# A change to a kernel

A Trainium2 kernel in raw Bass. Each change is traced through the code before it is run; then its result is given, and at the end why.

## The inputs

From the reference program:

~~~python
D_MODEL = 1024
BATCH = 1
SEQ = 2048
DEPTH = 2
HEAD_DIM = 64
Q_BLOCK = 128
EPS = 1e-6
A_HEADS = 8
A_GROUPS = ((128, 1), (512, 4), (2048, 16))
A_WIDTH = A_HEADS * HEAD_DIM
B_HEADS = 8
B_WIDTH = B_HEADS * HEAD_DIM
B_KV_DIM = HEAD_DIM
IDX_HEADS = 8
IDX_DIM = 32
IDX_TOPK = 256
C_HEADS = 16
C_WIDTH = C_HEADS * HEAD_DIM
EVEN_WIDTH = A_WIDTH + B_WIDTH
EVEN_SPLITS = (A_WIDTH, A_WIDTH, A_WIDTH, A_WIDTH,
               B_WIDTH, B_KV_DIM, B_KV_DIM, B_WIDTH,
               IDX_HEADS * IDX_DIM, IDX_DIM, IDX_HEADS)
ODD_SPLITS = (C_WIDTH, C_WIDTH, C_WIDTH, C_WIDTH, C_HEADS)
kernel_name = "hybrid_dilated_dsa_fox_block"
_drawn_inputs = setup_inputs
def setup_inputs(seed: int = 0) -> dict:
    key = jax.random.key(seed)
    ks = jax.random.split(key, 16)
    n_even = (DEPTH + 1) // 2
    n_odd = DEPTH // 2
    even_in = sum(EVEN_SPLITS)
    odd_in = sum(ODD_SPLITS)
    def gain(k, *shape):
        return 1.0 + 0.02 * jax.random.normal(k, shape, jnp.float32)
    def dense(k, *shape):
        return jax.random.normal(k, shape, jnp.float32) * (shape[-2] ** -0.5)
    return {
        "x": jax.random.normal(ks[0], (BATCH, SEQ, D_MODEL), jnp.float32),
        "even_norm": gain(ks[1], n_even, D_MODEL),
        "even_w_in": dense(ks[2], n_even, D_MODEL, even_in),
        "even_q_norm_a": gain(ks[3], n_even, HEAD_DIM),
        "even_k_norm_a": gain(ks[4], n_even, HEAD_DIM),
        "even_q_norm_b": gain(ks[5], n_even, HEAD_DIM),
        "even_k_norm_b": gain(ks[6], n_even, HEAD_DIM),
        "even_k_norm_idx": gain(ks[7], n_even, IDX_DIM),
        "even_w_out": dense(ks[8], n_even, EVEN_WIDTH, D_MODEL),
        "odd_norm": gain(ks[9], n_odd, D_MODEL),
        "odd_w_in": dense(ks[10], n_odd, D_MODEL, odd_in),
        "odd_b_forget": 3.0 + 0.5 * jax.random.normal(ks[11], (n_odd, C_HEADS), jnp.float32),
        "odd_q_norm": gain(ks[12], n_odd, HEAD_DIM),
        "odd_k_norm": gain(ks[13], n_odd, HEAD_DIM),
        "odd_w_out": dense(ks[14], n_odd, C_WIDTH, D_MODEL),
    }
def setup_inputs(seed=0):
    import zlib
    import numpy as np
    out = dict(_drawn_inputs(seed))
    spreads = {}
    factors = {'even_q_norm_a': 8.0,
     'even_k_norm_a': 8.0,
     'even_q_norm_b': 8.0,
     'even_k_norm_b': 8.0,
     'odd_norm': 8.0,
     'odd_q_norm': 8.0,
     'odd_k_norm': 8.0}
    for name, (base, spread) in spreads.items():
        noise = np.random.default_rng([zlib.crc32(name.encode()), seed]).standard_normal(out[name].shape)
        drawn = base * np.exp(spread * noise) if base else spread * noise
        out[name] = __import__('jax').numpy.asarray(drawn.astype(out[name].dtype))
    for name, factor in factors.items():
        out[name] = (out[name] * factor).astype(out[name].dtype)
    return out
~~~

## The kernel

This version passes the check below. Parts that the changes do not touch are left out, as marked.

~~~python
from contextlib import ExitStack
import numpy as np
import concourse.bass as bass
from concourse import mybir
F32 = mybir.dt.float32
F32R = mybir.dt.float32r
BF16 = mybir.dt.bfloat16
I32 = mybir.dt.int32
ALU = mybir.AluOpType
ACT = mybir.ActivationFunctionType
AX = mybir.AxisListType.X
P = 128
T = 2048
D = 1024
KC = D // P
NT = T // P
TG = 512
NG = T // TG
HD = 64
# ... lines 20 to 23 left out
IDX_H = 8
# ... lines 25 to 27 left out
C_H = 16
# ... lines 29 to 49 left out
    def sb(self, name, shape, dt=F32, side="left"):
        return self.ctx.enter_context(self.nc.sbuf_tensor(self.prefix + name, shape, dt, side=side))
    def ps(self, name, shape, dt=F32):
        return self.ctx.enter_context(self.nc.psum_tensor(self.prefix + "ps_" + name, shape, dt))
    def sem(self, name):
        self.sems.append(self.ctx.enter_context(self.nc.semaphore(self.prefix + name)))
        return self.sems[-1]
    def kept(self, name, uses):
        sem, at = self.of_dmas[name]
        self.of_dmas[name] = (sem, at + 16 * uses)
        return sem, at
    def block(self):
        return self.blocks.enter_context(self.nc.Block())
def f32(ap):
    return ap.bitcast(F32)
def stand_alone(eng, passed):
    eng.sem_inc(passed, 1)
# ... lines 67 to 73 left out
    ident, ident_b, causal, mean_head, mean_mix, eps = consts
    with Names(nc, "const_") as n:
        filled, done = n.sem("filled"), n.sem("done")
        block = n.block()
# ... lines 78 to 105 left out
        gain_in, summed, rooted = n.sem("gain_in"), n.sem("summed"), n.sem("rooted")
        x_in = [n.sem(f"x_in{i}") for i in range(SLOTS)]
        inverted, normed, transposed = n.sem("inverted"), n.sem("normed"), n.sem("transposed")
        hi_done, lo_done = n.sem("hi_done"), n.sem("lo_done")
        block = n.block()
        @block.sync
        def _(sp):
            sp.dma_start(g[:, :], gain.broadcast_to((P, D))).then_inc(gain_in, 16)
            def turn(t0, count):
                for b in range(count):
                    t = t0 + b
                    sp.wait_ge(transposed, t + 1)
                    sp.dma_start(xt[b][:, :], x[bass.ds(t * P, P), :]).then_inc(x_in[b], 16)
            turns(sp, NT, turn)
# ... lines 120 to 160 left out
class Projection:
    def __init__(self, n, w, c0, count, xh, xl):
        self.w, self.c0, self.count, self.xh, self.xl = w, c0, count, xh, xl
# ... lines 164 to 166 left out
        self.bank = [n.ps(f"bank{i}", [P, TG]) for i in range(NG)]
# ... lines 168 to 189 left out
    def group(self, pe, c, b, g):
# ... lines 191 to 194 left out
        for k in range(KC):
            for m, (w, x) in enumerate(passes):
                last = pe.matmul(self.bank[g][:, :], w[:, k, :], x[:, k, g * TG:(g + 1) * TG],
# ... lines 198 to 201 left out
def lagged(count, first, second):
    steps = [(b, g) for b in range(count) for g in range(NG)]
# ... lines 204 to 208 left out
def project_norm(nc, name, w, c0, count, xh, xl, mean, eps, gains, out, wi=None):
    with Names(nc, name) as n:
# ... lines 211 to 214 left out
        squared, averaged, inverted = n.sem("squared"), n.sem("averaged"), n.sem("inverted")
        rooted, hi_done = n.sem("rooted"), n.sem("hi_done")
        lo_done, hi_out, lo_out, wi_done = n.sem("lo_done"), [n.sem(f"hi_out{i}") for i in range(2)], [n.sem(f"lo_out{i}") for i in range(2)], n.sem("wi_done")
        block = n.block()
        @block.gpsimd
        def _(pool):
            pj.weights(pool)
# ... lines 222 to 224 left out
            def turn(c, k):
                def average(b, g):
                    s = (c + b) * NG + g
                    pe.wait_ge(squared, s + 1)
                    pe.wait_ge(rooted, s + 1)
                    pe.matmul(ms[g % 2][:, :], mean[:, :], sq[g % 2][:, :], start=True, stop=True).then_inc(averaged, 1)
                lagged(k, lambda b, g: pj.group(pe, c, b, g), average)
# ... lines 232 to 294 left out
def project_value(nc, name, w, c0, count, xh, xl, ident, out):
    with Names(nc, name) as n:
# ... lines 297 to 299 left out
        turned, stored, v_out = n.sem("turned"), n.sem("stored"), [n.sem(f"v_out{i}") for i in range(2)]
        block = n.block()
        @block.gpsimd
        def _(pool):
            pj.weights(pool)
        @block.tensor
        def _(pe):
            pj.start(pe)
            pe.sem_inc(turned, 2)
            def turn(c, k):
                def back(b, g):
# ... lines 311 to 313 left out
                    for u in range(TG // P):
                        last = pe.transpose(tp[g % 2][:, u * P:(u + 1) * P], vt[g % 2][:, u * P:(u + 1) * P], ident[:, :])
# ... lines 316 to 321 left out
            def turn(c, k):
                for b in range(k):
                    for g in range(NG):
                        s = (c + b) * NG + g
                        act.wait_ge(pj.multiplied, s + 1 + pj.START)
                        act.wait_ge(turned, s + 1)
                        act.activation(vt[g % 2][:, :], pj.bank[g][:, :], ACT.Copy).then_inc(pj.bank_free, 1)
# ... lines 329 to 332 left out
            def turn(c, k):
                for b in range(k):
                    for g in range(NG):
                        s = (c + b) * NG + g
                        dve.wait_ge(turned, s + 1 + 2)
                        dve.wait_ge(v_out[g % 2], stores(c + b, g) + 16)
                        dve.tensor_copy(vo[g % 2][:, :], tp[g % 2][:, :]).then_inc(stored, 1)
# ... lines 340 to 344 left out
            def turn(c, k):
                for b in range(k):
                    for g in range(NG):
                        s = (c + b) * NG + g
                        sp.wait_ge(stored, s + 1 + 2)
                        sp.dma_start(out[g * TG:(g + 1) * TG, bass.ds((c + b) * P, P)].rearrange(
                            "(u p) c -> p u c", p=P), vo[g % 2][:, :].rearrange("p (u c) -> p u c", c=P)).then_inc(v_out[g % 2], 16)
# ... lines 352 to 359 left out
        block = n.block()
        @block.gpsimd
        def _(pool):
            pj.weights(pool)
        @block.tensor
        def _(pe):
            pj.start(pe)
            def turn(c, k):
                for b in range(k):
                    for g in range(NG):
                        pj.group(pe, c, b, g)
            turns(pe, count, turn)
# ... lines 372 to 374 left out
            def turn(c, k):
                for b in range(k):
                    for g in range(NG):
                        s = (c + b) * NG + g
                        act.wait_ge(pj.multiplied, s + 1 + pj.START)
                        act.wait_ge(z_out[g % 2], stores(c + b, g) + 16)
                        act.activation(z[g % 2][:, :], pj.bank[g][:, :], ACT.Silu).then_inc(pj.bank_free, 1)
# ... lines 382 to 386 left out
            def turn(c, k):
                for b in range(k):
                    for g in range(NG):
                        s = (c + b) * NG + g
                        sp.wait_ge(pj.bank_free, s + 1 + NG)
                        sp.dma_start(out[bass.ds((c + b) * P, P), g * TG:(g + 1) * TG], z[g % 2][:, :]).then_inc(z_out[g % 2], 16)
# ... lines 393 to 400 left out
        block = n.block()
        @block.gpsimd
        def _(pool):
            pj.weights(pool)
        @block.tensor
        def _(pe):
            pj.start(pe)
            def turn(c, k):
                for b in range(k):
                    for g in range(NG):
                        pj.group(pe, c, b, g)
            turns(pe, count, turn)
# ... lines 413 to 455 left out
def project_forget(nc, name, w, c0, xh, xl, b_forget, out):
    with Names(nc, name) as n:
        pj = Projection(n, w, c0, 1, xh, xl)
        f, e, m = (n.sb(a, [C_H, T]) for a in "fem")
        bias, one = n.sb("bias", [C_H, 1]), n.sb("one", [C_H, 1])
        b_in, ready, f_done, e_done, m_done, c_out = (n.sem(a) for a in ("b_in", "ready", "f_done", "e_done", "m_done", "c_out"))
        block = n.block()
        @block.gpsimd
        def _(pool):
            pj.weights(pool)
        @block.tensor
        def _(pe):
            pj.start(pe)
            for g in range(NG):
                pj.group(pe, 0, 0, g)
        @block.scalar
        def _(act):
# ... lines 473 to 475 left out
            for g in range(NG):
                act.wait_ge(pj.multiplied, g + 1 + pj.START)
                act.activation(f[:, g * TG:(g + 1) * TG], pj.bank[g][0:C_H, :], ACT.Identity,
                               bias=bias[:, :]).then_inc(f_done, 1)
# ... lines 480 to 486 left out
        def _(dve):
# ... lines 488 to 494 left out
            dve.tensor_scalar(e[:, :], m[:, :], 0.0, None, ALU.mult).then_inc(m_done, 1)
            dve.wait_ge(m_done, 3)
            dve.tensor_tensor_scan(f[:, :], m[:, :], e[:, :], 0.0, ALU.add, ALU.add).then_inc(m_done, 1)
        @block.sync
        def _(sp):
            sp.dma_start(bias[:, :], b_forget).then_inc(b_in, 16)
            sp.wait_ge(m_done, 4)
            sp.dma_start(out, f[:, :]).then_inc(c_out, 16)
            sp.wait_ge(c_out, 16)
def tile_keys(i):
    return (i + 1) * P
def packed(i, first=0):
# ... lines 507 to 513 stand in the diff
    row0 = E_MIX * P + HD
    with Names(nc, "index_") as n:
# ... lines 516 to 525 stand in the diff
        rectified = n.sem("rectified")
        added = n.sem("added")
        block = n.block()
        @block.sync
        def _(sp):
            for row, half in ((0, 0), (32, 0), (64, 1), (96, 1)):
                sp.dma_start(f32(keys[row:row + IDX_D, :]), norms[half, row0:row0 + IDX_D, :]).then_inc(k_in, 16)
            def turn(h, k):
                for b in range(k):
                    sp.wait_ge(q_free, h + b + 1)
                    for row, half in ((0, 0), (32, 1), (64, 0), (96, 1)):
                        sp.dma_start(f32(q[b][row:row + IDX_D, :]), qi[half, bass.ds((h + b) * IDX_D, IDX_D), :]).then_inc(q_in[b], 16)
            turns(sp, IDX_H, turn)
        @block.gpsimd
        def _(pool):
            pool.memset(scores[:, :], 0.0).then_inc(cleared, 1)
            pool.wait_ge(cleared, 1)
            for i in PICKED:
                d = scores[:, packed(i + 1, FIRST_PICKED) - P:packed(i + 1, FIRST_PICKED)]
                pool.affine_select(out=d, in_=d, compare_op=ALU.is_ge, fill=NEG, base=0, pattern=[[-1, P]],
                                   channel_multiplier=1).then_inc(cleared, 1)
# ... lines 547 to 556 stand in the diff
                    pe.wait_ge(q_in[b], h * 32 + 64)
                    for m, (i, c, width) in enumerate(parts):
                        at = b * NP + m
                        pe.wait_ge(rectified, h * NP + at + 1)
                        for x in range(0, width, TG):
                            y = min(x + TG, width)
                            last = pe.matmul(s_ps[at % 2][:, x:y],
                                             q[b][:, i * P:(i + 1) * P], keys[:, c + x:c + y], start=True, stop=True)
                        last.then_inc(scored, 1)
                    pe.wait_ge(scored, (h + b + 1) * NP)
                    pe.sem_inc(q_free, 1)
            turns(pe, IDX_H, turn)
        @block.scalar
        def _(act):
            act.sem_inc(rectified, 2)
            def turn(h, k):
                for b in range(k):
                    for m, (i, c, width) in enumerate(parts):
                        at = b * NP + m
                        act.wait_ge(scored, h * NP + at + 1)
                        act.wait_ge(added, h * NP + at + 1)
                        act.activation(r[at % 2][:, 0:width], s_ps[at % 2][:, 0:width], ACT.Relu).then_inc(rectified, 1)
            turns(act, IDX_H, turn)
# ... lines 580 to 588 stand in the diff
                    for m, (i, c, width) in enumerate(parts):
                        at = b * NP + m
                        dve.wait_ge(rectified, h * NP + at + 1 + 2)
                        if m == 0:
                            dve.wait_ge(added, (h + b) * NP + 2)
                        sums = scores[:, packed(i, FIRST_PICKED) + c:packed(i, FIRST_PICKED) + c + width]
                        dve.scalar_tensor_tensor(out=sums, in0=r[at % 2][:, 0:width],
                                                 scalar=w[:, bass.ds(h + (i * IDX_H + b), 1)], in1=sums,
                                                 op0=ALU.mult, op1=ALU.add).then_inc(added, 1)
            turns(dve, IDX_H, turn)
def pick_top_keys(nc, scores, causal, mask):
# ... lines 600 to 603 left out
    with Names(nc, "pick_") as n:
        u, bit, cand, flip, thr, keep = (n.sb(a, [P, COLS], I32) for a in ("u", "bit", "cand", "flip", "thr", "keep"))
        minus, count, limit, above, least, move, need = (n.sb(a, [P, COLS]) for a in (
            "minus", "count", "limit", "above", "least", "move", "need"))
# ... lines 608 to 613 left out
        block = n.block()
        t_f = thr[:, :].bitcast(F32)
        def row(i):
# ... lines 617 to 622 left out
        def _(act):
            with act.Fori(0, 32) as r:
                act.wait_ge(asked, r + 1)
                for m, i in enumerate(on_act):
                    if m >= 2:
                        act.wait_ge(act_counted, r * len(on_act) + (m - 1))
                    act.activation(act_out[m % 2][:, 0:tile_keys(i)], row(i), ACT.Sign, bias=minus[:, col(i)],
                                   accum_out=count[:, col(i)]).then_inc(act_counted, 1)
        @block.gpsimd
        def _(pool):
            for i in range(FIRST_PICKED):
                if i:
                    pool.memset(mask[:, packed(i):packed(i + 1) - P], 0.0).then_inc(masked, 1)
                pool.tensor_copy(mask[:, packed(i + 1) - P:packed(i + 1)], causal[:, :]).then_inc(masked, 1)
        @block.vector
        def _(dve):
# ... lines 639 to 646 left out
            with dve.Fori(0, 32) as r:
# ... lines 648 to 659 left out
                for m, i in enumerate(on_dve):
                    if m >= 2:
                        dve.wait_ge(step, base + 5 + m - 1)
                    dve.tensor_scalar(dve_out[m % 2][:, 0:tile_keys(i)], row(i), t_f[:, col(i)], None, ALU.is_ge, ALU.add,
                                      accum_out=count[:, col(i)]).then_inc(step, 1)
# ... lines 665 to 680 left out
            for m, i in enumerate(PICKED):
                if m >= 2:
                    dve.wait_ge(step, at + 4 + m - 1)
                dve.tensor_scalar(dve_out[m % 2][:, 0:tile_keys(i)], row(i), t_f[:, col(i)], None, ALU.is_gt, ALU.add,
                                  accum_out=above[:, col(i)]).then_inc(step, 1)
# ... lines 686 to 689 left out
            for i in on_act:
                keys = tile_keys(i)
# ... lines 692 to 706 left out
            for m, i in enumerate(on_act):
                if m >= 2:
                    dve.wait_ge(step, at + m - 1)
                dve.tensor_scalar(dve_out[m % 2][:, 0:tile_keys(i)], row(i), kth[:, col(i)], None, ALU.is_gt, ALU.add,
                                  accum_out=above[:, col(i)]).then_inc(step, 1)
# ... lines 712 to 715 left out
            for i in PICKED:
                keys = tile_keys(i)
                e, k, f = eq[:, 0:keys], rank[:, 0:keys], far[:, 0:keys]
                dve.wait_ge(step, at)
                dve.tensor_scalar(e, row(i), kth[:, col(i)], None, ALU.is_equal).then_inc(step, 1)
                dve.wait_ge(step, at + 1)
                dve.tensor_tensor_scan(k, e, e, 0.0, ALU.add, ALU.max).then_inc(step, 1)
                dve.wait_ge(step, at + 2)
                dve.scalar_tensor_tensor(out=f, in0=k, scalar=need[:, col(i)], in1=e, op0=ALU.is_le,
                                         op1=ALU.mult).then_inc(step, 1)
                dve.wait_ge(step, at + 3)
                dve.scalar_tensor_tensor(out=e, in0=row(i), scalar=kth[:, col(i)], in1=f, op0=ALU.is_gt,
                                         op1=ALU.add).then_inc(step, 1)
                dve.wait_ge(step, at + 4)
                dve.tensor_scalar(mask[:, packed(i):packed(i + 1)], e, 1.0, -NEG, ALU.subtract, ALU.mult).then_inc(step, 1)
                at += 5
def chunks(i):
    return [(c, min(TG, tile_keys(i) - c)) for c in range(0, tile_keys(i), TG)]
def attention(nc, name, kind, heads, norms, q_row, k_row, values, y, y_col, ident, ident_b, causal=None, mask=None,
# ... lines 735 to 797 stand in the diff
                        sp.dma_start(f32(qb[b][(1 - half) * HD:(2 - half) * HD, :]), q_rows).then_inc(head_in[b], 16)
                        if own_kv:
                            sp.dma_start(f32(k_sb[b][half * HD:(half + 1) * HD, :]),
                                         norms[half, bass.ds(head * HD + k_row, HD), :]).then_inc(head_in[b], 16)
                    if own_kv:
                        sp.dma_start(v_sb[b][:, :, :], values[:, bass.ds(head * HD, HD)].rearrange(
                            "(t p) d -> p t d", p=P)).then_inc(head_in[b], 16)
                    if kind == "forget":
                        sp.dma_start(bias[b][:, :], forget[bass.ds(head, 1), :].broadcast_to((P, T))).then_inc(head_in[b], 16)
        @block.gpsimd
        def _(pool):
            if kind == "forget":
                return
            for b in range(2):
                pool.memset(slope[b][:, :], -(2.0 ** -(b + 1))).then_inc(built, 1)
            if kind == "dilated":
                pool.iota(dist_i, pattern=[[-1, T]], base=T - P, channel_multiplier=1).then_inc(built, 1)
                pool.wait_ge(built, 3)
                pool.tensor_copy(dist[:, :], dist_i).then_inc(built, 1)
                pool.wait_ge(bias_done, 1)
            else:
                pool.iota(dist[:, :], pattern=[[-1, T]], base=T - P, channel_multiplier=1,
                          allow_small_or_imprecise_dtypes=True).then_inc(built, 1)
                pool.sem_inc(bias_done, 1)
# ... lines 822 to 830 stand in the diff
                    pool.wait_ge(built, base)
                    if kind == "dilated":
                        pool.tensor_tensor(bias[b][:, :], bias[b][:, :], log_count[:, :], ALU.add).then_inc(built, 1)
                        pool.wait_ge(built, base + 1)
                    pool.sem_inc(bias_done, 1)
                    stand_alone(pool, passed_pool)
                    pool.tensor_scalar(slope[b][:, :], slope[b][:, :], 0.25, None, ALU.mult).then_inc(built, 1)
# ... lines 838 to 971 stand in the diff
    at = 0
    def chain(ins):
        ins.then_inc(ones, 1)
    for g, (window, dil) in enumerate(GROUPS):
        if dil > 1:
            dve.tensor_scalar(part_i, dist_i, dil - 1, None, ALU.bitwise_and).then_inc(ones, 1)
            dve.wait_ge(ones, at + 1)
            dve.tensor_scalar(scratch[:, :], part_i, 0.0, None, ALU.is_equal).then_inc(ones, 1)
            dve.wait_ge(ones, at + 2)
            dve.scalar_tensor_tensor(out=scratch[:, :], in0=dist[:, :], scalar=float(window), in1=scratch[:, :],
                                     op0=ALU.is_le, op1=ALU.mult).then_inc(ones, 1)
            dve.wait_ge(ones, at + 3)
            dve.tensor_tensor(log_count[:, :], log_count[:, :], scratch[:, :], ALU.add).then_inc(ones, 1)
# ... lines 985 to 989 left out
    count = part_i.bitcast(F32)
# ... lines 991 to 1005 left out
def project_out(nc, name, y, gates, w_out, x, ident, out):
    with Names(nc, name) as n:
# ... lines 1008 to 1015 left out
        staged, turned = n.sem("staged"), n.sem("turned")
# ... lines 1017 to 1020 left out
        block = n.block()
# ... lines 1022 to 1028 left out
            def turn(t0, k):
                for b in range(k):
                    sp.wait_ge(added, t0 + b + 1 + 2)
                    sp.dma_start(out[bass.ds((t0 + b) * P, P), :], xt[b][:, :]).then_inc(o_out[b], 16)
# ... lines 1033 to 1060 left out
            def turn(t0, k):
                for b in range(k):
                    stage(t0 + b, b)
                for b in range(k):
                    hi(t0 + b, b)
            turns(act, NT, turn)
        @block.tensor
        def _(pe):
            pe.sem_inc(turned, 2)
            pe.sem_inc(multiplied, 2)
            def turn(t0, k):
                for b in range(k):
# ... lines 1073 to 1075 left out
                    for c in range(KC):
                        last = pe.transpose(tp[b][:, c * P:(c + 1) * P], ys[b][:, c * P:(c + 1) * P], ident[:, :])
                    last.then_inc(turned, 1)
                for b in range(k):
# ... lines 1080 to 1082 left out
                    for c in range(KC):
                        if b == 0:
                            pe.wait_ge(w_split, 2 * c + 2)
                        for o in range(0, D, TG):
                            for m, (l, r) in enumerate(((yh, wh), (yh, wl), (yl, wh))):
                                last = pe.matmul(acc[b][:, o:o + TG], l[b][:, c * P:(c + 1) * P], r[:, c, o:o + TG],
# ... lines 1089 to 1109 left out
def load_gains(nc, name, gains, src, queries):
    with Names(nc, name) as n:
        g_in, scaled = n.sem("g_in"), n.sem("scaled")
        block = n.block()
        @block.sync
        def _(sp):
            sp.dma_start(gains[:, 0:src.shape[1]], src).then_inc(g_in, 16)
        @block.vector
        def _(dve):
            dve.wait_ge(g_in, 16)
            for c, z in queries:
                dve.tensor_scalar(gains[:, c:z], gains[:, c:z], SCALE, None, ALU.mult).then_inc(scaled, 1)
            dve.wait_ge(scaled, len(queries))
def trunk(nc, x, even_norm, even_w, even_gains, even_w_out, odd_norm, odd_w, odd_gains, b_forget, odd_w_out, out, **dev):
    def dram(name, shape, dt=F32):
        return dev[name] if name in dev else nc.dram_tensor(name, shape, dt, kind="Internal").ap()
    norms = dram("norms", (2, 16 * P, T))
    qi = dram("qi", (2, 2 * P, T))
    values = dram("values", (T, D))
    gates = dram("gates", (D, T))
    forget = dram("forget", (C_H, T))
    x1 = dram("x1", (T, D))
    with Names(nc, "trunk_") as n:
        Names.of_dmas = {a: (n.sem(a), 0) for a in ("w_in", "z_in0", "z_in1", "x_in0", "x_in1")}
        ident, ident_b, causal = n.sb("ident", [P, P]), n.sb("ident_b", [P, P], BF16), n.sb("causal", [P, P], BF16)
        mean_head, mean_mix, eps = n.sb("mean_head", [P, P]), n.sb("mean_mix", [P, P]), n.sb("eps", [P, 1])
        gains = n.sb("gains", [P, 16])
# ... lines 1137 to 1148 stand in the diff
            y = m.sb("y", [P, NT, D])
            attention(nc, "dilated_", "dilated", A_H, norms, 0, 4 * P, values, y, 0, ident, ident_b)
            with Names(nc, "even_mask_") as r:
# ... lines 1152 to 1158 stand in the diff
            project_out(nc, "even_out_", y, gates, even_w_out, x, ident, x1)
        load_gains(nc, "odd_gains_", gains, odd_gains, ((0, 8),))
        with Names(nc, "odd_x_") as r:
            xh, xl = r.sb("xh", [P, KC, T], F32R), r.sb("xl", [P, KC, T], F32R)
            norm_transpose(nc, "odd_nt_", x1, odd_norm, eps, ident, xh, xl)
            project_norm(nc, "odd_qk_", odd_w, O_NORM, 16, xh, xl, mean_head, eps, gains, norms)
            project_value(nc, "odd_v_", odd_w, O_VAL, 8, xh, xl, ident, values)
            project_gate(nc, "odd_z_", odd_w, O_GATE, 8, xh, xl, gates)
            project_forget(nc, "odd_f_", odd_w, O_FG, xh, xl, b_forget, forget)
        with Names(nc, "odd_") as m:
            y = m.sb("y", [P, NT, D])
            attention(nc, "forget_", "forget", C_H, norms, 0, 8 * P, values, y, 0, ident, ident_b, causal=causal,
                      forget=forget)
            project_out(nc, "odd_out_", y, gates, odd_w_out, x1, ident, out)
def lay_out(inputs):
    even, odd = inputs["even_w_in"][0], inputs["odd_w_in"][0]
    a, b = A_H * HD, B_H * HD
    cuts = np.cumsum([a, a, a, a, b, HD, HD, b, IDX_H * IDX_D, IDX_D, IDX_H])[:-1]
    qa, ka, va, za, qb, kb, vb, zb, qi, ki, wi = np.split(even, cuts, axis=1)
# ... lines 1178 to 1209 left out
~~~

## The check

Each version is built for the chip and then run in the instruction-level simulator with its race detector on. The run must end, and the outputs must be finite and agree with the reference within bounds. A version can fail by a data race, a semaphore race, a deadlock, NaN or inf, wrong values, a read of memory that it has not written, or a refusal by the build. The simulator fills memory that was never written with NaN and refuses most reads of bytes that still belong to an earlier tile.

## Change 1, to the kernel above

~~~diff
--- before.py
+++ after.py
@@ -507,7 +507,23 @@
     return sum(tile_keys(k) for k in range(first, i))
 FIRST_PICKED = TOPK // P
 PICKED = range(FIRST_PICKED, NT)
-def index_scores(nc, norms, qi, wi, ident, scores):
+def index_weights(nc, wi, ident, w):
+    with Names(nc, "index_w_") as n:
+        w_ps = n.ps("w", [P, NT * IDX_H])
+        turned, copied = n.sem("turned"), n.sem("copied")
+        block = n.block()
+        @block.tensor
+        def _(pe):
+            for i in range(NT):
+                last = pe.transpose(w_ps[:, i * IDX_H:(i + 1) * IDX_H], wi[96:96 + IDX_H, i * P:(i + 1) * P],
+                                    ident[96:96 + IDX_H, 96:96 + IDX_H])
+            last.then_inc(turned, 1)
+        @block.vector
+        def _(dve):
+            dve.wait_ge(turned, 1)
+            dve.tensor_copy(w[:, :], w_ps[:, :]).then_inc(copied, 1)
+            dve.wait_ge(copied, 1)
+def index_scores(nc, norms, qi, w, scores):
     WIDE = 1024
     parts = [(i, c, min(WIDE, tile_keys(i) - c)) for i in PICKED for c in range(0, tile_keys(i), WIDE)]
     NP = len(parts)
@@ -516,10 +532,8 @@
         keys = n.sb("keys", [P, T], F32R)
         q = [n.sb(f"q{i}", [P, T], F32R) for i in range(2)]
         r = [n.sb(f"r{i}", [P, WIDE]) for i in range(2)]
-        w = n.sb("w", [P, NT * IDX_H])
         s_ps = [n.ps(f"s{i}", [P, WIDE]) for i in range(2)]
-        w_ps = n.ps("w", [P, TG])
-        k_in, cleared, w_turned, w_done = n.sem("k_in"), n.sem("cleared"), n.sem("w_turned"), n.sem("w_done")
+        k_in, cleared = n.sem("k_in"), n.sem("cleared")
         q_in = [n.sem(f"q_in{i}") for i in range(2)]
         q_free = n.sem("q_free")
         scored = n.sem("scored")
@@ -547,10 +561,6 @@
         @block.tensor
         def _(pe):
             pe.sem_inc(q_free, 2)
-            for i in range(NT):
-                last = pe.transpose(w_ps[:, i * IDX_H:(i + 1) * IDX_H], wi[96:96 + IDX_H, i * P:(i + 1) * P],
-                                    ident[96:96 + IDX_H, 96:96 + IDX_H])
-            last.then_inc(w_turned, 1)
             pe.wait_ge(k_in, 64)
             def turn(h, k):
                 for b in range(k):
@@ -580,9 +590,6 @@
         @block.vector
         def _(dve):
             dve.sem_inc(added, 2)
-            dve.wait_ge(w_turned, 1)
-            dve.tensor_copy(w[:, :], w_ps[:, 0:NT * IDX_H]).then_inc(w_done, 1)
-            dve.wait_ge(w_done, 1)
             dve.wait_ge(cleared, 1 + len(PICKED))
             def turn(h, k):
                 for b in range(k):
@@ -735,63 +742,81 @@
               forget=None):
     order = [t for pair in zip(range(NT // 2), range(NT - 1, NT // 2 - 1, -1)) for t in pair]
     steps = [(b, i) for b in range(2) for i in order]
-    first = [sum(len(chunks(i)) for _, i in steps[:s]) for s in range(len(steps))]
-    BODY, STEPS = first[-1] + len(chunks(steps[-1][1])), len(steps)
-    assert BODY % 4 == 0 and STEPS % 2 == 0
+    banks = [(s, key, width) for s, (_, i) in enumerate(steps) for key, width in chunks(i)]
+    first = [min(m for m, x in enumerate(banks) if x[0] == s) for s in range(len(steps))]
+    last = [max(m for m, x in enumerate(banks) if x[0] == s) for s in range(len(steps))]
+    BODY, STEPS, TURNS = len(banks), len(steps), heads // 2
+    LEAD, LAG, LONG = (6, 2, 2) if kind == "picked" else (8, 2, 3)
+    S_SLOTS, T_SLOTS, PT_SLOTS, O_SLOTS, ROW_SLOTS = 4, 3, 4, 4, 8
+    P_SLOTS = {0: 3, 1: LONG}
+    assert BODY % S_SLOTS == BODY % PT_SLOTS == STEPS % O_SLOTS == STEPS % ROW_SLOTS == 0
     own_kv = kind != "picked"
     LOADS = 4 + (3 if own_kv else 0) + (1 if kind == "forget" else 0)
-    SBANKS = 4
+    def before(x, slots, count):
+        return x - slots if x >= slots else max(z for z in range(count) if z % slots == x % slots) - count
+    def row_slot(s):
+        return s % 2, s // 2 % P_SLOTS[s % 2]
+    def row_before(s):
+        return 2 * before(s // 2, P_SLOTS[s % 2], STEPS // 2) + s % 2
+    copier = [0 if m % T_SLOTS else 1 for m in range(BODY)]
+    COPIES = [copier.count(e) for e in range(2)]
+    def copies(m):
+        return copier[:m + 1].count(copier[m])
     with Names(nc, name) as n:
         k_sb = [n.sb(f"k{i}", [P, T], F32R) for i in range(2 if own_kv else 1)]
         v_sb = [n.sb(f"v{i}", [P, NT, HD]) for i in range(2 if own_kv else 1)]
         qa = [n.sb(f"qa{i}", [P, T], F32R) for i in range(2)]
         qb = [n.sb(f"qb{i}", [P, T], F32R) for i in range(2)]
         bias = [n.sb(f"bias{i}", [P, T]) for i in range(2)]
-        p_sb = [n.sb(f"p{i}", [P, T]) for i in range(2)]
-        pt = [n.sb(f"pt{i}", [P, TG]) for i in range(4)]
-        tops = [n.sb(f"tops{i}", [P, NG]) for i in range(2)]
-        shift, total, inv = ([n.sb(f"{a}{i}", [P, 1]) for i in range(2)] for a in ("shift", "total", "inv"))
-        s_ps = [n.ps(f"s{i}", [P, TG]) for i in range(SBANKS)]
-        t_ps = [n.ps(f"t{i}", [P, TG]) for i in range(2)]
-        o_ps = [n.ps(f"o{i}", [P, TG]) for i in range(2)]
+        p_sb = {x: [n.sb(f"p{x}_{i}", [P, T if x else T // 2]) for i in range(P_SLOTS[x])] for x in P_SLOTS}
+        pt = [n.sb(f"pt{i}", [P, TG]) for i in range(PT_SLOTS)]
+        tops = [n.sb(f"tops{i}", [P, NG]) for i in range(ROW_SLOTS)]
+        shift, total, inv = ([n.sb(f"{a}{i}", [P, 1]) for i in range(ROW_SLOTS)] for a in ("shift", "total", "inv"))
+        s_ps = [n.ps(f"s{i}", [P, TG]) for i in range(S_SLOTS)]
+        t_ps = [n.ps(f"t{i}", [P, TG]) for i in range(T_SLOTS)]
+        o_ps = n.ps("o", [P, O_SLOTS, HD])
         passed_dve, passed_pool = n.sem("passed_dve"), n.sem("passed_pool")
         kv_in = n.sem("kv_in")
         head_in = [n.sem(f"head_in{i}") for i in range(2)]
-        head_done = n.sem("head_done")
-        scored = n.sem("scored")
-        biased = n.sem("biased")
-        topped = n.sem("topped")
-        exped = n.sem("exped")
-        p_free = n.sem("p_free")
-        turned = n.sem("turned")
+        scored, topped, exped, inverted = n.sem("scored"), n.sem("topped"), n.sem("exped"), n.sem("inverted")
+        biased, turned, summed, y_done = n.sem("biased"), n.sem("turned"), n.sem("summed"), n.sem("y_done")
         copied = [n.sem("copied_act"), n.sem("copied_dve")]
-        summed = n.sem("summed")
-        y_done = n.sem("y_done")
-        inverted = n.sem("inverted")
-        bias_done = n.sem("bias_done")
-        built = n.sem("built")
+        bias_done, built = n.sem("bias_done"), n.sem("built")
         if kind != "forget":
             dist = n.sb("dist", [P, T])
             slope = [n.sb(f"slope{i}", [P, 1]) for i in range(2)]
         if kind == "dilated":
             log_count = n.sb("log_count", [P, T])
-            dist_i, part_i = p_sb[0][:, :].bitcast(I32), p_sb[1][:, :].bitcast(I32)
+            dist_i, part_i = p_sb[1][0][:, :].bitcast(I32), p_sb[1][1][:, :].bitcast(I32)
         block = n.block()
-        def bank(s, c):
-            return first[s] + c
+        def row_of(s):
+            x, slot = row_slot(s)
+            return p_sb[x][slot]
         def bias_at(i, c, width):
             at = c if kind == "forget" else T - tile_keys(i) + c
             return slice(at, at + width)
+        def head_used(eng, j, b):
+            eng.wait_ge(summed, j * BODY + (last[(b + 1) * NT - 1] + 1))
+        def over_turns(eng, turn):
+            if TURNS > 1:
+                with eng.Fori(0, TURNS - 1) as j:
+                    turn(j, False)
+            turn(TURNS - 1, True)
+        def ahead(j, m, is_last, do):
+            if m + LEAD < BODY:
+                do(j, m + LEAD)
+            elif not is_last:
+                do(j + 1, m + LEAD - BODY)
         @block.sync
         def _(sp):
             if not own_kv:
                 for half in range(2):
                     sp.dma_start(f32(k_sb[0][half * HD:(half + 1) * HD, :]), norms[half, k_row:k_row + HD, :]).then_inc(kv_in, 16)
                 sp.dma_start(v_sb[0][:, :, :], values[:, 0:HD].rearrange("(t p) d -> p t d", p=P)).then_inc(kv_in, 16)
-            with sp.Fori(0, heads // 2) as j:
+            with sp.Fori(0, TURNS) as j:
                 for b in range(2):
                     head = j * 2 + b
-                    sp.wait_ge(head_done, head + 1)
+                    head_used(sp, j, b)
                     for half in range(2):
                         q_rows = norms[half, bass.ds(head * HD + q_row, HD), :]
                         sp.dma_start(f32(qa[b][half * HD:(half + 1) * HD, :]), q_rows).then_inc(head_in[b], 16)
@@ -822,9 +847,9 @@
                 pool.wait_ge(built, 3)
             at = 4 if kind == "dilated" else 3
             PER = 3 if kind == "dilated" else 2
-            with pool.Fori(0, heads // 2) as j:
+            with pool.Fori(0, TURNS) as j:
                 for b in range(2):
-                    pool.wait_ge(head_done, j * 2 + b + 1)
+                    head_used(pool, j, b)
                     stand_alone(pool, passed_pool)
                     pool.tensor_scalar(bias[b][:, :], dist[:, :], slope[b][:, 0:1], None, ALU.mult).then_inc(built, 1)
                     base = j * (2 * PER) + (at + b * PER + 1)
@@ -838,134 +863,141 @@
                     pool.wait_ge(built, base + PER - 1)
         @block.tensor
         def _(pe):
-            pe.sem_inc(head_done, 2)
-            pe.sem_inc(p_free, 2)
-            pe.sem_inc(summed, 4)
+            pe.sem_inc(turned, BODY)
+            pe.sem_inc(summed, BODY)
             if not own_kv:
                 pe.wait_ge(kv_in, 48)
-            def score(j, s):
+            def score(j, m):
+                s, key, width = banks[m]
                 b, i = steps[s]
-                if i == order[0]:
+                if s % NT == 0 and key == 0:
                     pe.wait_ge(head_in[b], j * (16 * LOADS) + 16 * LOADS)
+                pe.wait_ge(biased, (j + 1) * BODY + (m - S_SLOTS + 1))
                 kk = k_sb[b if own_kv else 0]
-                for c, (key, width) in enumerate(chunks(i)):
-                    m = bank(s, c)
-                    pe.wait_ge(biased, j * BODY + (m + 1))
-                    out = s_ps[m % SBANKS]
-                    masks = []
-                    if kind == "picked":
-                        masks = [(0, width, mask[:, packed(i) + key:packed(i) + key + width])]
-                    elif kind == "forget" and c == len(chunks(i)) - 1:
-                        masks = [(width - P, width, causal[:, :])]
-                    pe.matmul(out[:, 0:width], qa[b][:, i * P:(i + 1) * P], kk[:, key:key + width], start=True, stop=False)
-                    last = pe.matmul(out[:, 0:width], qb[b][:, i * P:(i + 1) * P], kk[:, key:key + width],
-                                     start=False, stop=not masks)
-                    for x, z, m_sb in masks:
-                        last = pe.matmul(out[:, x:z], ident_b[:, :], m_sb, start=False, stop=True)
-                    last.then_inc(scored, 1)
-            def turn_and_sum(j, s):
+                out = s_ps[m % S_SLOTS]
+                masks = []
+                if kind == "picked":
+                    masks = [(0, width, mask[:, packed(i) + key:packed(i) + key + width])]
+                elif kind == "forget" and m == last[s]:
+                    masks = [(width - P, width, causal[:, :])]
+                pe.matmul(out[:, 0:width], qa[b][:, i * P:(i + 1) * P], kk[:, key:key + width], start=True, stop=False)
+                end = pe.matmul(out[:, 0:width], qb[b][:, i * P:(i + 1) * P], kk[:, key:key + width],
+                                start=False, stop=not masks)
+                for x, z, m_sb in masks:
+                    end = pe.matmul(out[:, x:z], ident_b[:, :], m_sb, start=False, stop=True)
+                end.then_inc(scored, 1)
+            def turn_over(j, m):
+                s, key, width = banks[m]
+                if m == first[s]:
+                    pe.wait_ge(exped, j * STEPS + (s + 1))
+                z = before(m, T_SLOTS, BODY)
+                e = copier[z % BODY]
+                pe.wait_ge(copied[e], (j + (1 if z >= 0 else 0)) * COPIES[e] + copies(z % BODY))
+                for x in range(0, width, P):
+                    end = pe.transpose(t_ps[m % T_SLOTS][:, x:x + P], row_of(s)[:, key + x:key + x + P], ident[:, :])
+                end.then_inc(turned, 1)
+            def add_up(j, m):
+                s, key, width = banks[m]
                 b, i = steps[s]
-                parts = chunks(i)
-                vv = v_sb[b if own_kv else 0]
-                def turn(c):
-                    m = bank(s, c)
-                    key, width = parts[c]
-                    pe.wait_ge(copied[m % 2], j * (BODY // 2) + (m // 2 + 1))
-                    for x in range(0, width, P):
-                        last = pe.transpose(t_ps[m % 2][:, x:x + P], p_sb[s % 2][:, key + x:key + x + P], ident[:, :])
-                    last.then_inc(turned, 1)
-                def add(c):
-                    m = bank(s, c)
-                    key, width = parts[c]
-                    pe.wait_ge(copied[m % 2], j * (BODY // 2) + (m // 2 + 2))
-                    if c == 0:
-                        pe.wait_ge(y_done, j * STEPS + (s + 1))
-                    for x in range(0, width, P):
-                        t = (key + x) // P
-                        last = pe.matmul(o_ps[s % 2][:, 0:HD], pt[m % 4][:, x:x + P], vv[:, t, :],
-                                         start=(t == 0), stop=(t == i))
-                    last.then_inc(summed, 1)
-                pe.wait_ge(exped, j * STEPS + (s + 1))
-                for c in range(len(parts)):
-                    turn(c)
-                    if c:
-                        add(c - 1)
-                pe.wait_ge(turned, j * BODY + bank(s, len(parts) - 1) + 1)
-                pe.sem_inc(p_free, 1)
-                add(len(parts) - 1)
-                if i == order[-1]:
-                    pe.wait_ge(summed, j * BODY + bank(s, len(parts) - 1) + 1 + 4)
-                    pe.sem_inc(head_done, 1)
-            with pe.Fori(0, heads // 2) as j:
-                score(j, 0)
-                for s in range(STEPS):
-                    if s + 1 < STEPS:
-                        score(j, s + 1)
-                    turn_and_sum(j, s)
-        def copy_part(eng, do, j, s, odd):
-            _, i = steps[s]
-            for c, (key, width) in enumerate(chunks(i)):
-                m = bank(s, c)
-                if m % 2 == odd:
-                    eng.wait_ge(turned, j * BODY + (m + 1))
-                    eng.wait_ge(summed, j * BODY + (m + 1))
-                    do(pt[m % 4][:, 0:width], t_ps[m % 2][:, 0:width]).then_inc(copied[odd], 1)
+                pe.wait_ge(copied[copier[m]], (j + 1) * COPIES[copier[m]] + copies(m))
+                if m == first[s]:
+                    pe.wait_ge(y_done, (j + 1) * STEPS + (s - O_SLOTS + 1))
+                for x in range(0, width, P):
+                    t = (key + x) // P
+                    end = pe.matmul(o_ps[:, s % O_SLOTS, :], pt[m % PT_SLOTS][:, x:x + P], v_sb[b if own_kv else 0][:, t, :],
+                                    start=(t == 0), stop=(t == i))
+                end.then_inc(summed, 1)
+            def turn(j, is_last):
+                for m in range(BODY):
+                    ahead(j, m, is_last, score)
+                    turn_over(j, m)
+                    if m >= LAG:
+                        add_up(j, m - LAG)
+                for m in range(BODY - LAG, BODY):
+                    add_up(j, m)
+            for m in range(LEAD):
+                score(0, m)
+            over_turns(pe, turn)
+        def copy(eng, do, j, m):
+            _, _, width = banks[m]
+            eng.wait_ge(turned, (j + 1) * BODY + (m + 1))
+            eng.wait_ge(summed, (j + 1) * BODY + (m - PT_SLOTS + 1))
+            do(pt[m % PT_SLOTS][:, 0:width], t_ps[m % T_SLOTS][:, 0:width]).then_inc(copied[copier[m]], 1)
         @block.scalar
         def _(act):
-            act.sem_inc(copied[0], 1)
+            act.sem_inc(copied[0], COPIES[0])
             def exp(j, s):
-                keys = tile_keys(steps[s][1])
+                p = row_of(s)[:, 0:tile_keys(steps[s][1])]
                 act.wait_ge(topped, j * STEPS + (s + 1))
-                act.wait_ge(y_done, j * STEPS + (s + 1))
-                act.activation(p_sb[s % 2][:, 0:keys], p_sb[s % 2][:, 0:keys], ACT.Exp, bias=shift[s % 2][:, :],
-                               accum_out=total[s % 2][:, :]).then_inc(exped, 1)
-            with act.Fori(0, heads // 2) as j:
-                exp(j, 0)
-                for s in range(STEPS):
-                    copy_part(act, lambda o, x: act.activation(o, x, ACT.Copy), j, s, 0)
-                    if s + 1 < STEPS:
-                        exp(j, s + 1)
+                act.wait_ge(y_done, (j + 1) * STEPS + (s - ROW_SLOTS + 1))
+                act.activation(p, p, ACT.Exp, bias=shift[s % ROW_SLOTS][:, :],
+                               accum_out=total[s % ROW_SLOTS][:, :]).then_inc(exped, 1)
+            def exp_after(j, m):
+                if m in last:
+                    act_step = last.index(m)
+                    exp(j, act_step)
+            def turn(j, is_last):
+                for m in range(BODY):
+                    if m + LEAD - 1 < BODY:
+                        exp_after(j, m + LEAD - 1)
+                    elif not is_last:
+                        exp_after(j + 1, m + LEAD - 1 - BODY)
+                    if copier[m] == 0:
+                        copy(act, lambda o, x: act.activation(o, x, ACT.Copy), j, m)
+            for m in range(LEAD - 1):
+                exp_after(0, m)
+            over_turns(act, turn)
         @block.vector
         def _(dve):
-            dve.sem_inc(biased, SBANKS)
-            dve.sem_inc(copied[1], 1)
-            dve.sem_inc(y_done, 2)
+            dve.sem_inc(biased, BODY)
+            dve.sem_inc(copied[1], COPIES[1])
+            dve.sem_inc(y_done, STEPS)
             if kind == "dilated":
                 group_counts(dve, n, dist, dist_i, part_i, log_count, bias[0], built)
                 dve.sem_inc(bias_done, 1)
-            def add_bias(j, s):
+            def add(j, m):
+                s, key, width = banks[m]
                 b, i = steps[s]
-                if i == order[0] and kind != "forget":
+                if s % NT == 0 and key == 0 and kind != "forget":
                     dve.wait_ge(bias_done, j * 2 + (b + 2))
-                for c, (key, width) in enumerate(chunks(i)):
-                    m = bank(s, c)
-                    dve.wait_ge(scored, j * BODY + (m + 1))
-                    if c == 0:
-                        dve.wait_ge(p_free, j * STEPS + (s + 1))
-                    stand_alone(dve, passed_dve)
-                    dve.tensor_tensor_reduce(p_sb[s % 2][:, key:key + width], s_ps[m % SBANKS][:, 0:width],
-                                             bias[b][:, bias_at(i, key, width)], 1.0, -3e38, ALU.add, ALU.max,
-                                             tops[s % 2][:, c:c + 1]).then_inc(biased, 1)
-                dve.wait_ge(biased, j * BODY + (bank(s, len(chunks(i)) - 1) + 1 + SBANKS))
-                dve.tensor_reduce(shift[s % 2][:, :], tops[s % 2][:, 0:len(chunks(i))], AX, ALU.max,
-                                  negate=True).then_inc(topped, 1)
+                dve.wait_ge(scored, j * BODY + (m + 1))
+                if m == first[s]:
+                    z = row_before(s)
+                    dve.wait_ge(turned, (j + (1 if z >= 0 else 0)) * BODY + (last[z % STEPS] + 1))
+                stand_alone(dve, passed_dve)
+                row = s % ROW_SLOTS
+                dve.tensor_tensor_reduce(row_of(s)[:, key:key + width], s_ps[m % S_SLOTS][:, 0:width],
+                                         bias[b][:, bias_at(i, key, width)], 1.0, -3e38, ALU.add, ALU.max,
+                                         tops[row][:, key // TG:key // TG + 1]).then_inc(biased, 1)
+                if m == last[s]:
+                    dve.wait_ge(biased, (j + 1) * BODY + (m + 1))
+                    dve.tensor_reduce(shift[row][:, :], tops[row][:, 0:key // TG + 1], AX, ALU.max,
+                                      negate=True).then_inc(topped, 1)
+            def invert(j, s):
+                dve.wait_ge(exped, j * STEPS + (s + 1))
+                dve.reciprocal(inv[s % ROW_SLOTS][:, :], total[s % ROW_SLOTS][:, :]).then_inc(inverted, 1)
             def finish(j, s):
                 b, i = steps[s]
-                dve.wait_ge(exped, j * STEPS + (s + 1))
-                dve.reciprocal(inv[s % 2][:, :], total[s % 2][:, :]).then_inc(inverted, 1)
                 dve.wait_ge(inverted, j * STEPS + (s + 1))
-                dve.wait_ge(summed, j * BODY + (bank(s, len(chunks(i)) - 1) + 1 + 4))
-                dve.tensor_scalar(y[:, i, bass.ds(j * (2 * HD) + (b * HD + y_col), HD)], o_ps[s % 2][:, 0:HD],
-                                  inv[s % 2][:, 0:1], None, ALU.mult).then_inc(y_done, 1)
-            with dve.Fori(0, heads // 2) as j:
-                add_bias(j, 0)
-                for s in range(STEPS):
-                    if s + 1 < STEPS:
-                        add_bias(j, s + 1)
-                    if s:
-                        finish(j, s - 1)
-                    copy_part(dve, dve.tensor_copy, j, s, 1)
-                finish(j, STEPS - 1)
+                dve.wait_ge(summed, (j + 1) * BODY + (last[s] + 1))
+                dve.tensor_scalar(y[:, i, bass.ds(j * (2 * HD) + (b * HD + y_col), HD)], o_ps[:, s % O_SLOTS, :],
+                                  inv[s % ROW_SLOTS][:, 0:1], None, ALU.mult).then_inc(y_done, 1)
+            def turn(j, is_last):
+                done = 0
+                for m in range(BODY):
+                    ahead(j, m, is_last, add)
+                    if copier[m] == 1:
+                        copy(dve, dve.tensor_copy, j, m)
+                    if m in last:
+                        invert(j, last.index(m))
+                    if m - LAG - 1 in last:
+                        finish(j, last.index(m - LAG - 1))
+                        done += 1
+                for s in range(done, STEPS):
+                    finish(j, s)
+            for m in range(LEAD):
+                add(0, m)
+            over_turns(dve, turn)
 def group_counts(dve, n, dist, dist_i, part_i, log_count, scratch, built):
     ones = n.sem("counted")
     dve.wait_ge(built, 4)
@@ -1137,12 +1169,14 @@
         constants(nc, (ident, ident_b, causal, mean_head, mean_mix, eps))
         load_gains(nc, "even_gains_", gains, even_gains, ((0, 4), (8, 12)))
         with Names(nc, "even_") as m:
-            wi = m.sb("wi", [P, T])
+            w_idx = m.sb("w_idx", [P, NT * IDX_H])
             with Names(nc, "even_x_") as r:
+                wi = r.sb("wi", [P, T])
                 xh, xl = r.sb("xh", [P, KC, T], F32R), r.sb("xl", [P, KC, T], F32R)
                 norm_transpose(nc, "even_nt_", x, even_norm, eps, ident, xh, xl)
                 project_norm(nc, "even_qk_", even_w, E_NORM, 12, xh, xl, mean_head, eps, gains, norms)
                 project_norm(nc, "even_mix_", even_w, E_MIX, 1, xh, xl, mean_mix, eps, gains, norms, wi=wi)
+                index_weights(nc, wi, ident, w_idx)
                 project_value(nc, "even_v_", even_w, E_VAL, 5, xh, xl, ident, values)
                 project_gate(nc, "even_z_", even_w, E_GATE, 8, xh, xl, gates)
                 project_index(nc, "even_qi_", even_w, E_IDX, 2, xh, xl, qi)
@@ -1152,7 +1186,7 @@
                 mask = r.sb("mask", [P, packed(NT)], BF16, side="right")
                 with Names(nc, "even_scores_") as q:
                     scores = q.sb("scores", [P, packed(NT, FIRST_PICKED)])
-                    index_scores(nc, norms, qi, wi, ident, scores)
+                    index_scores(nc, norms, qi, w_idx, scores)
                     pick_top_keys(nc, scores, causal, mask)
                 attention(nc, "picked_", "picked", B_H, norms, 8 * P, E_MIX * P, values[:, A_H * HD:], y, A_H * HD,
                           ident, ident_b, mask=mask)
~~~

### Trace

1. The hunks, in order.
- `index_weights` is new: PSUM tile `w_ps` [P,128], semaphores `turned` and `copied`, output `w`. `index_scores` loses its own `w`, `w_ps`, `w_turned` and `w_done`.
- `attention` setup: `banks`, `first`, `last`, LEAD/LAG/LONG, slot counts, `before`, `row_before`, `copier`, `copies`. Buffers: `p_sb` split into short and long rows, 8-slot `tops/shift/total/inv`, PSUM 4+3+1 tiles, with `o_ps` one tile of 4 slots. `head_done` and `p_free` go.
- Sync and gpsimd: `head_used` waits on `summed`.
- Tensor: `score`, `turn_over`, `add_up` run bank by bank, with LEAD carried into the next turn.
- Scalar and vector: `exp_after`, `copy`, `add`, `invert`, `finish`.
- `trunk`: `w_idx` outlives `wi`, which moves into `even_x_`.

2. Index weights. Does `w` have its bytes before `index_scores` reads it? The `even_mix_` projection takes `wi=wi`, and `index_weights` follows it. DVE does `dve.wait_ge(turned, 1)`, copies [P,128], then waits `copied`. The transposes write 16 x 8 = 128 columns, exactly the tile, and one increment on the last covers them because the Trainium skill (TensorE) says MATMULs complete in program order. The removed `w_done` wait protected a copy now in an earlier block. Closed.

3. Space. PSUM in attention: 4 + 3 + 1 = 8 banks, which fits. SBUF in `picked_`, bytes per partition: k 8192, v 4096, qa, qb and bias 49152, short rows 3 x 4096 = 12288, long rows 2 x 8192 = 16384, pt 8192, dist 8192, small tiles about 232. That is 106728. Mask adds 136 x 128 x 2 = 34816 and y adds 65536, making 207080. Constants, gains and `w_idx` add 2628, giving 209708 against about 208 KiB. Padding about 34 small tiles to 32 bytes adds near 1 KiB and still fits. `dilated_` comes to about 199 KiB. Closed.

4. Bank numbering. `order` is 0,15,1,14,...,7,8. Chunks are 1 for i=0..3, 2 for 4..7, 3 for 8..11, 4 for 12..15: 40 per head. BODY = 80, STEPS = 32, and the divisibility assert holds. The first banks are s0: 0; s1: 1..4; s2: 5; s3: 6..9. The last are s30 (i=7, 1024 keys): 75,76 and s31 (i=8, 1152 keys): 77,78,79. Short rows hold 1024 keys, enough for i=7.

5. Are the score banks and small slots guarded? `score` waits `(j + 1) * BODY + (m - S_SLOTS + 1)` against an initial 80, so bank m waits for add m-4. `total` is guarded by `y_done` of s-8, since the wait is `(j+1)*32+(s-7)`. `inv` follows through `exped`. `tops` and `shift` are covered because the row wait reaches s-8 or a nearer predecessor, whose `turned` implies `exped` and `topped`. Closed.

6. Transpose slots. T_SLOTS = 3 does not divide 80. For m=0, `before` gives 78-80 = -2, which is slot 0; m=1 gives -1 and m=2 gives -3. COPIES is 53 on ACT and 27 on DVE, since `copier` is 1 where m%3==0. At j=0, m=0 the wait is 0 + copies(78) = 27, met by the initial 27. For m=75 it is z=72, on DVE, needing 27 + 25 = 52. The arithmetic is right.

7. `o_ps`. `add_up` writes slot s%4 of one bank while `finish` reads slot s-1 of that bank. Is that ordered? `add_up` waits only for `y_done` of s-4, so matmuls of bank 1 (s1) may run during `finish(0)`. Groups are consecutive on PE, so `start=True` spoils no open sum. The skill's PSUM page does say that TensorE writing and VectorE reading one bank x quadrant collide even at disjoint columns. This is a possible overlap, dependent on timing. It remains open as a candidate.

8. Row buffers across a turn. Rows have 3 slots of each kind in `dilated_` (LEAD 8, LONG 3), and each kind has 16 steps per turn; 16%3 = 1. For s=0, `before(0, 3, 16)` is 15-16 = -1, so `row_before` is -2, step 30. Both sit in short slot 0. Thus step 0 of turn 1 needs the row just used by step 30. `add(1, 0)` waits `turned` >= 1*80 + last[30] + 1 = 157, meaning transpose 76 of turn 0.

9. When does DVE issue that wait? `ahead(j, m, is_last, add)` at m=72 calls `do(j + 1, 72 + 8 - 80)` = `add(1, 0)`. TURNS is 4, so `is_last` is false in turn 0. The line stands before `copy(dve, dve.tensor_copy, j, m)`, and copier[72] = 1. So while DVE waits, its copies are m=0,3,...,69: 24, and `copied[1]` = 27 + 24 = 51.

10. Can PE reach transpose 76? At loop 74 PE does `turn_over(74)`, whose slot needs copy 71, made by ACT. Then `add_up(0, 72)` waits `copied[copier[72]]` >= 27 + copies(72) = 27 + 25 = 52. The value is 51, so PE stops with `turned` = 80 + 75 = 155. DVE needs 157. Even without `add_up`, `turn_over(75)` waits for the same 52. Only DVE's loop 72 copy can supply it, and that comes after the blocked wait. No other engine increments `copied[1]` or `turned`. This is a cycle on every schedule.

11. Does an earlier engine escape it? ACT copies only m not divisible by 3 and cannot make copy 72. The scores are not the obstacle: `score(0..79)` and `add(0..79)` are issued by loop 71, so `exped` for s30 arrives. The long row would meet the same trouble next: `add(1, 1)` at loop 73 needs transpose 79.

12. `picked_`, with LEAD 6. `add(1, 0)` comes at loop 74, after copy 72, and needs transpose 76. Transposes 75 and 76 need copies 72 and 73 and scores 81 and 82, which need adds 77 and 78. All are available, so it would advance. `forget_` shares 8 and 3 and stalls as `dilated_` does. Within a turn the rows are far apart: s7 (bank 16, loop 8) needs only transpose 4.

13. Weighing. The wait cycle between DVE loop 72 and PE loop 74 of the first `dilated_` turn is certain whatever the timing. The shared `o_ps` bank of step 7 is a timing-dependent collision that could be reported sooner, but it is not certain. The forecast is a deadlock in the dilated attention, with DVE holding at `turned` 157 and PE at `copied[1]` 52.

Verdict before the run: it deadlocks (chance of passing: 3 in 100).

### Result

The version failed with a data race.

~~~text
PsumBankConflict: PSUM bank conflict (core 0): DVE READ(dilated_ps_o) and the earlier PE WRITE(dilated_ps_o) both use PSUM bank 7, partitions 0-31, and nothing orders them: the earlier instruction is PE instruction #3006 and engine DVE is only synchronized with PE instructions through #3002.
Prior Instruction I-3385 :  PE Matmult out=[dt.float32@dilated_ps_o_set+64:[[256, 128], [1, 64]]] in=[dt.float32@dilated_v0_set+192:[[1024, 128], [1, 64]], dt.float32@dilated_pt1_set+384:[[512, 128], [1, 128]]] start_tensor_calc=False stop_tensor_calc=False tile_size=(128, 128) tile_position=(0, 0)  update:S[dilated_summed]++1
Current Instruction I-6740 : DVE TensorScalarPtr out=[dt.float32@even_y_set:R[DVE_tmp_6738][[16384, 128], [1, 64]]] in=[dt.float32@dilated_ps_o_set:[[256, 128], [1, 64]], dt.float32@dilated_inv0_set:[[1, 128], [1, 1]]] op0=AluOpType.mult reverse0=False op1=AluOpType.bypass reverse1=False apply_transpose=False is_tensor_scalar_addr=False is_scalar_tensor_tensor=False is_tensor_tensor_scan=False negate_second_output=False  update:S[dilated_y_done]++1
~~~

## Trying a fix

Step 7 found this fault: DVE's `finish` read of `dilated_ps_o` in bank 7 is ordered through PE #3002, not the #3006 matmul of the next step at offset 64. Only one live sum per bank is safe. Steps 8 to 10 found the hidden row cycle, which is mended too.

~~~diff
--- before.py
+++ after.py
@@ -747,7 +747,7 @@
     last = [max(m for m, x in enumerate(banks) if x[0] == s) for s in range(len(steps))]
     BODY, STEPS, TURNS = len(banks), len(steps), heads // 2
-    LEAD, LAG, LONG = (6, 2, 2) if kind == "picked" else (8, 2, 3)
-    S_SLOTS, T_SLOTS, PT_SLOTS, O_SLOTS, ROW_SLOTS = 4, 3, 4, 4, 8
-    P_SLOTS = {0: 3, 1: LONG}
+    LEAD, LAG, LONG = (6, 2, 2) if kind == "picked" else (8, 2, 4)
+    S_SLOTS, T_SLOTS, PT_SLOTS, O_SLOTS, ROW_SLOTS = 4, 3, 4, 1, 8
+    P_SLOTS = {0: 2, 1: LONG}
     assert BODY % S_SLOTS == BODY % PT_SLOTS == STEPS % O_SLOTS == STEPS % ROW_SLOTS == 0
     own_kv = kind != "picked"
~~~

With `O_SLOTS` 1, `add_up` waits for the previous `finish`, so no read meets a write. Short and long row counts now divide 16: at loop 72 `add(1, 0)` needs transpose 71, not 76, and no row wait reaches beyond the preceding loop. `dilated_` grows by 4096 bytes to about 207660 of about 208 KiB, plus padding; `picked_` shrinks. The tighter wait places `finish` and `add_up` in one loop, where `finish` needs only earlier sums. A hidden fault in later kinds remains the main risk. Chance of passing: 84 in 100.

The patched version passed the check.

The pass confirms that the patched order satisfies the detector; it was not run on a chip. "Only one live sum per bank is safe" is too broad: finished sums may share a bank if every TensorE write is ordered with the reads. The patch cures the fault, but gives up three of the four output slots, the overlap of `finish` with the next step's sums, and one short row. The row edit was not tested alone, so the deadlock remains unproven by a run.

## Why change 1 failed

The deciding rule, from the Trainium skill's PSUM page, is that two engines must be ordered per bank x quadrant, even at disjoint columns. Before the change `o_ps` was two whole-bank tiles, each reused after `y_done` of step s-2. The second rule is that a row wait must not need a transpose that depends on a copy DVE issues later. On a chip, an overlap can raise `PSUM_COLLISION`, with wrong data for the reader.

The trace in hindsight. Step 7 found the cause, then called it "a possible overlap, dependent on timing" and traced no first steps. The race detector asks whether a wait orders the pair, not whether the pair overlaps. For step 1 the `y_done` threshold is 32 + 1 - 4 + 1 = 30, already met by the initial 32. PE issues `add_up(0, 1)` and DVE issues `finish(0, 0)` each in its own loop 3, which would have settled it.

Step 13 ranked the deadlock first as certain, though it lies at DVE loop 72, long after loop 3 of the same turn. Its arithmetic recounts correctly, but no run reached it. In the patched version the short row's predecessor is step 28, and PE makes transpose 71 in its loop 71 without needing copy 72.

To carry over. When separate PSUM tiles are merged into slots of one bank, check that any two accesses by different engines in one 32-partition quadrant of that bank are ordered, even where they touch different slots. Treat a missing order met in the first loops as coming before a deadlock late in the turn.
